# A change to a kernel

A Trainium2 kernel in raw Bass. Each change is traced through the code before it is run; then its result is given, and at the end why.

## The inputs

From the reference program:

~~~python
D_MODEL = 1024
BATCH = 1
SEQ = 512
DEPTH = 1
HEAD_DIM = 64
BRANCH_W = D_MODEL // 4
N_BRANCH = 4
N_HEADS = BRANCH_W // HEAD_DIM
SC_K = 3
SB_BLOCK = 128
SSM_GROUPS = 2
SSM_STATE = 64
SSM_CONV_K = 4
SSM_CHUNK = 256
SSM_CONV_DIM = BRANCH_W + 2 * SSM_GROUPS * SSM_STATE
MOBA_BLOCK = 256
MOBA_TOPK = 3
MOBA_QCHUNK = 128
SEQ_MULTIPLE = 256
FFN_HIDDEN = ((8 * D_MODEL + 3 * 256 - 1) // (3 * 256)) * 256
RMS_EPS = 1e-6
W_A_IN = 3 * BRANCH_W
W_B_IN = 3 * BRANCH_W
W_C_IN = BRANCH_W + SSM_CONV_DIM + N_HEADS
W_D_IN = 3 * BRANCH_W
W_G_IN = N_BRANCH * D_MODEL
IN_SPLITS = [W_A_IN, W_A_IN + W_B_IN, W_A_IN + W_B_IN + W_C_IN,
             W_A_IN + W_B_IN + W_C_IN + W_D_IN]
N_IN = W_A_IN + W_B_IN + W_C_IN + W_D_IN + W_G_IN
CHUNK = 64
EPS = 1e-6
ATT_HEADS = 16
ATT_KV_HEADS = 2
ATT_GROUP = ATT_HEADS // ATT_KV_HEADS
ATT_WIDTH = ATT_HEADS * HEAD_DIM
KV_WIDTH = ATT_KV_HEADS * HEAD_DIM
WINDOW = 128
WINDOW_CHUNKS = WINDOW // CHUNK
ROPE_THETA = 500000.0
def setup_inputs(seed=0):
    out = dict(first_inputs(seed))
    for name, value in second_inputs(seed + 1).items():
        if name != "x":
            out[name + "_2"] = value
    return out
def setup_inputs(seed=0):
    import zlib
    import numpy as np
    out = dict(_drawn_inputs(seed))
    spreads = {}
    factors = {'ssm_conv_b': 4.486,
     'ssm_norm_g': 6.155,
     'norm2_g': 4.616,
     'final_g': 2.75,
     'norm_g_2': 3.039,
     'b_merge_2': 24.563,
     'att_sinks_2': 64.0,
     'sg_b_2': 2.889,
     'sg_ln_g_2': 8.0,
     'sg_ln_b_2': 28.96}
    for name, (base, spread) in spreads.items():
        noise = np.random.default_rng([zlib.crc32(name.encode()), seed]).standard_normal(out[name].shape)
        drawn = base * np.exp(spread * noise) if base else spread * noise
        out[name] = __import__('jax').numpy.asarray(drawn.astype(out[name].dtype))
    for name, factor in factors.items():
        out[name] = (out[name] * factor).astype(out[name].dtype)
    return out
~~~

## The kernel

This version passes the check below. Parts that the changes do not touch are left out, as marked.

~~~python
import numpy as np
import concourse.bass as bass
from concourse import mybir
from contextlib import ExitStack
SEQ, DM = 512, 1024
P = 128
KD = DM // P
TT = SEQ // P
HEADS, DH = 4, 64
BW = HEADS * DH
FFN = 2816
FT = FFN // P
# ... lines 13 to 15 left out
UC = 256
# ... lines 17 to 26 left out
PAR = {}
_at = 0
for _n, _w in (("g1", 8), ("ca", 6), ("cw", 16), ("cb", 4), ("ng", 2), ("dsk", 2), ("g2", 8), ("fg", 8),
               ("ng2", 8), ("bm", 16), ("fg2", 8), ("sink", 16), ("dtb", 4), ("alog", 4),
               ("eps", 1)):
    PAR[_n] = (_at, _w)
    _at += _w
NPAR = _at
REG = [(0, 512), (512, 384), (896, 256), (1152, 128)]
RBANK = [(0, 0), (1, 0), (2, 0), (1, 384)]
QREG = [(1152, 128), (896, 256), (512, 384), (0, 512)]
QBANK = [(1, 384), (2, 0), (1, 0), (0, 0)]
BANKS = [(0, 512, 0), (1, 512, 512), (2, 256, 0)]
RUNS = [(0, 0, 0, 512), (1, 0, 512, 384), (2, 0, 896, 256), (1, 384, 1152, 128)]
def build_program(nc, x, par, cst1, cst2a, cst2b, w_in, w_branch, w_o, w_gu, w_down, w_in2, sg_w, sg_b, ln_g,
                  ln_b, w_ao, w_so, w_o2, out):
    f32, f32r = mybir.dt.float32, mybir.dt.float32r
    ALU, ACT = mybir.AluOpType, mybir.ActivationFunctionType
    AX = mybir.AxisListType
    EXP_LN, EXP_TANH = "natural_log_exp_and_others", "exp_and_others"
    ctx = ExitStack()
    with ctx:
        base = (nc.sbuf_base + 31) // 32 * 32
        def place(name, shape, kb, dt=f32):
            return nc.alloc_sbuf_tensor_at(name, shape, dt, offset=base + int(kb * KB))
        sems = {}
        def sem(name):
            if name not in sems:
                sems[name] = ctx.enter_context(nc.semaphore(name))
            return sems[name]
        raw = place("raw", [P, 2, 8, UC], 0)
        whi = place("whi", [P, 2, 8, UC], 16, f32r)
        wlo = place("wlo", [P, 2, 8, UC], 32, f32r)
# ... lines 60 to 62 left out
        xT = place("xT", [P, KD, SEQ], 60)
        hh = place("hh", [P, KD, SEQ], 76, f32r)
        hl = place("hl", [P, KD, SEQ], 92, f32r)
        c1 = place("c1", [P, 1024], 108)
        prm = place("prm", [P, NPAR], 112)
# ... lines 68 to 77 left out
        U0 = Z0 + 32
        mh = place("mh", [P, KD, SEQ], U0, f32r)
        ml = place("ml", [P, KD, SEQ], U0 + 16, f32r)
        xs = place("xs", [P, 2, SEQ], U0)
        bm = place("bmat", [P, SEQ], U0 + 4)
        cm = place("cmat", [P, SEQ], U0 + 6)
        sz = place("sz", [P, 2, SEQ], U0 + 8)
        xdt = place("xdt", [P, TT, BW], U0 + 12)
# ... lines 86 to 91 stand in the diff
        ydh = place("ydh", [P, 2, SEQ], U0, f32r)
        ydl = place("ydl", [P, 2, SEQ], U0 + 4, f32r)
        qb = place("qb", [P, 2, SEQ], Z0 + 64)
        kb = place("kb", [P, 2, SEQ], Z0 + 68)
        vb = place("vb", [P, TT, BW], Z0 + 72)
# ... lines 97 to 102 left out
        dec = place("dec", [P, 1280], T0 + 9)
        stl = place("stl", [P, 1280], T0 + 4)
        stsp = place("stsp", [P, 1280], T0 + 9)
        mp = place("mp", [P, 1280], T0 + 4)
        mpt = place("mpt", [P, 1280], T0 + 9)
# ... lines 108 to 112 left out
        acc0 = place("acc0", [P, SEQ], Z0)
        sq0 = place("sq0", [P, 2, SEQ], Z0 + 2)
# ... lines 115 to 119 left out
        acc2 = place("acc2", [P, SEQ], Z0 + 34)
# ... lines 121 to 167 left out
        ones = c1[:, 256:384]
# ... lines 169 to 171 left out
        def pcol(name, i, n=1):
            return prm[:, PAR[name][0] + i:PAR[name][0] + i + n]
# ... lines 174 to 183 left out
        fgng = sml[:, 124:132]
# ... lines 185 to 196 left out
        G = [ctx.enter_context(nc.psum_tensor(f"gemm{i}", [P, 512], f32)) for i in range(4)]
        M = [ctx.enter_context(nc.psum_tensor(f"mix{i}", [P, 512], f32)) for i in range(4)]
        STEPS, W_PER = KD * TT, 6
        def za_tile(m):
# ... lines 201 to 206 stand in the diff
        ORDER = (0, 2, 3, 1)
        N_B = 16
# ... lines 209 to 212 left out
        for part in FFN_PARTS:
# ... lines 214 to 224 left out
        def tiles_before(n):
            return 2 * n + 2 * min(max(n - n_b0, 0), N_B)
# ... lines 227 to 232 left out
        def _(sp):
            sp.dma_start(ident, cst1[:, 0:P]).then_inc(sem("start_in"), 16)
            sp.dma_start(prm[:, :], par).then_inc(sem("start_in"), 16)
            def load_x(q):
                sp.dma_start(xtm[:, :, q * 256:(q + 1) * 256],
                             x[:, q * 256:(q + 1) * 256].rearrange("(t p) c -> p t c", p=P)).then_inc(sem(f"x_in{q}"), 16)
            def load(n, src, dst=None):
# ... lines 240 to 246 stand in the diff
                load(n, cols(w_in, c, UC))
                if n == 0:
                    for q in range(4):
                        load_x(q)
                    sp.dma_start(c1[:, P:], cst1[:, P:]).then_inc(sem("c1_in"), 16)
                if n == 1:
                    sp.dma_start(wdt[:, :, :], cols(w_in, IN_DT, HEADS)).then_inc(sem("wdt_in"), 16)
            def stream(n0, count, sources):
                with sp.Fori(0, count // 2) as i:
                    for j in range(2):
                        u, slot = 2 * i + j, (n0 + j) % 2
# ... lines 258 to 264 stand in the diff
                return lambda u, slot: (cols(w, u * UC + c0, UC, k0, k), dst[:, slot, at:at + k])
            def both(*of):
                return lambda u, slot: [f(u, slot) for f in of]
            for q, br in enumerate(ORDER):
                stream(n_b0 + 4 * q, 4, both(tiles_of(w_in, IN_G + br * DM), tiles_of(w_branch[br], 0, 0, 2, raw_b)))
            stream(n_c0, 4, both(tiles_of(w_o, 0)))
            sp.wait_ge(sem("tile_done"), tiles_before(n_c0))
            sp.dma_start(cs2[:, :, :], cst2a.rearrange("p (a s) -> p a s", a=2)).then_inc(sem("c2_in"), 16)
            sp.dma_start(lng[:, :], ln_g.partition_broadcast(P)).then_inc(sem("c2_in"), 16)
            sp.dma_start(lnb[:, :], ln_b.partition_broadcast(P)).then_inc(sem("c2_in"), 16)
            sp.wait_ge(sem("m_lo"), KD)
            sp.dma_start(perm[:, :], cst2b).then_inc(sem("c2_in"), 16)
            sp.dma_start(bsb[:, :, :].rearrange("p g i -> p (g i)"), sg_b.partition_broadcast(P)).then_inc(sem("c2_in"), 16)
            for n0, part, h0 in ffn_units:
                stream(n0, part, lambda u, slot: [(cols(w_gu, (u + h0) * P + c, P), raw[:, slot, :, at:at + P])
                                                  for c, at in ((0, 0), (FFN, P))])
                half = part // 2
# ... lines 282 to 285 left out
            sp.wait_ge(sem("tile_done"), tiles_before(n_e0))
            sp.dma_start(sgw[:, :, :], sg_w.rearrange("g i j -> i g j")).then_inc(sem("sgw_in"), 16)
            def stream_pairs(n0, first, second):
                with sp.Fori(0, 4) as p:
                    for j, (w, c0) in enumerate((first, second)):
# ... lines 291 to 297 stand in the diff
            stream_pairs(n_ga, (w_in2, I2_GA), (w_ao, 0))
# ... lines 299 to 301 left out
            for t in range(TT):
                if t == 1:
                    sp.wait_ge(sem("out_act"), 1)
                else:
                    sp.wait_ge(sem("out_dve"), max(t, 1))
                sp.dma_start(out[t * P:(t + 1) * P, :], ot[:, t, :]).then_inc(sem("o_out"), 16)
            sp.wait_ge(sem("o_out"), 64)
        @block.gpsimd
# ... lines 310 to 319 stand in the diff
                        for s in range(2):
                            rest(2 * i + n0 + s, (n0 + s) % 2, with_b)
                if (n1 - n0) % 2:
# ... lines 323 to 326 left out
        MIX = {11: [("dt",)], 12: [("dtT",)], 13: [("xsT",)], 14: [("acs",)], 15: [("cb", 0)], 16: [("mh1", 0)],
               17: [("mh2", 0), ("mh1", 1)], 18: [("mh2", 1)], 19: [("cb", 1), ("mh1", 2)],
               20: [("mh2", 2), ("mh1", 3)], 21: [("mh2", 3)], 22: [("mn", 0)], 23: [("mn", 1)]}
        for h in range(HEADS):
            for slots, st in (((25 + 2 * h, 26 + 2 * h, 27 + 2 * h), "mo"), ((34 + 3 * h, 36 + 3 * h, 37 + 3 * h), "st")):
                for i, at in enumerate(slots):
                    step = (f"{st}{i + 1}", h)
                    if i == 2:
# ... lines 335 to 340 stand in the diff
        @block.tensor
        def _(pe):
            mm = nc.tensor.matmul
            def gemm_fm(T, n, s, xh, xl, kts, col, first, whi_=whi, wlo_=wlo, hook=None, ready=None, turn=None):
                bank = G[T % 4] if isinstance(T, int) else G[T[1]]
                Tv = T if isinstance(T, int) else T[0]
                if not isinstance(T, int) or T >= 4:
                    pe.wait_ge(sem("tile_free"), Tv - 3)
# ... lines 349 to 352 left out
                half = (3 * kts // 2 + 1) // 2
                for k in range(kts):
# ... lines 355 to 359 left out
                    w = whi_[:, s, k, col:col + P]
                    mm(bank[:, :], w, xh[:, k, :], start=(k == 0), stop=False)
# ... lines 362 to 369 stand in the diff
            def gemm_tm(T, n, c0, w_cols, per_bank, hook=None):
# ... lines 371 to 377 stand in the diff
                    for k in range(KD):
                        w, tok = slice(c0, c0 + w_cols), slice(t * P, (t + 1) * P)
                        mm(o, hh[:, k, tok], whi[:, s, k, w], start=(k == 0), stop=False)
                        mm(o, hl[:, k, tok], whi[:, s, k, w], start=False, stop=False)
# ... lines 382 to 431 left out
            def st_cb(g):
                pe.wait_ge(sem("silu"), 4)
                if g == 0:
                    pe.wait_ge(sem("dtv_read"), 1)
                    pe.wait_ge(sem("xdt"), 2)
# ... lines 437 to 443 left out
            def st_mh1(h):
# ... lines 445 to 450 left out
                for m in range(TT):
                    for part in (adtb, adtb_l):
                        last = mm(M[3][:, m * P:SEQ], part[:, m, :], upper_r[:, 0:SEQ - m * P],
                                  start=(m == 0 and part is adtb), stop=(m == TT - 1 and part is adtb_l))
                last.then_inc(sem("acsb_ps"), 1)
            def st_mh2(h):
# ... lines 457 to 467 stand in the diff
                    pe.wait_ge(sem("yrstd"), g)
                mm(M[1][:, :], ones, msq[:, g, :], start=True, stop=True).then_inc(sem("ysum_ps"), 1)
            def st_mo1(h):
                if h == 0:
                    pe.wait_ge(sem("tile_free"), tiles_before(9))
# ... lines 473 to 483 stand in the diff
                for n in (0, 1, 3, 2):
                    b, o = RBANK[n]
                    for c in range(n, TT):
# ... lines 487 to 512 stand in the diff
                pe.wait_ge(sem("st_lo"), h + 1)
                for n in (0, 1, 3, 2):
                    b, o = RBANK[n]
                    a, w = REG[n]
# ... lines 517 to 519 left out
                    for m in range(n + 1, TT):
                        a, w = REG[m]
                        for part in (st_h, st_l):
                            last = mm(M[b][:, o + (m - n) * P:o + REG[n][1]], tri[:, P:], part[:, a:a + w],
                                      start=False, stop=(m == TT - 1 and part is st_l))
# ... lines 525 to 536 stand in the diff
                        pe.wait_ge(sem("c1_in"), 16)
                        pe.wait_ge(sem("h_lo"), KD)
# ... lines 539 to 551 left out
            for i in range(N_B):
                n = n_b0 + i
                s = n % 2
                yhi, ylo = ((yh[0], yl[0]), (yh[1], yl[1]), (ydh, ydl), (yh[0], yl[0]))[i // 4]
                for j in range(2):
# ... lines 557 to 563 stand in the diff
                unit_fm(n_c0 + p, mh, ml, ready=None if p else ("m_lo", 0))
            for f, (n0, part, h0) in enumerate(ffn_units):
# ... lines 566 to 572 stand in the diff
                    for s in range(2):
                        n = 2 * i + n0 + s
                        for j in range(2):
                            b = (tiles_before(n0) + 2 * s + j) % 4
                            gemm_fm((4 * i + tiles_before(n0) + 2 * s + j, b), n, (n0 + s) % 2, hh, hl, KD, j * P, j == 0)
                for p in range(4):
                    unit_fm(n0 + part + p, ah, al, part, ready=None if p else ("act_lo", h0))
            T = tiles_before(n_e0)
# ... lines 581 to 587 stand in the diff
                for t in range(TT):
                    last = nc.tensor.transpose(M[2][:, t * P:(t + 1) * P], R[:, t * P:(t + 1) * P], ident)
# ... lines 590 to 594 left out
            def turn_keys():
                pe.wait_ge(sem("rcol_read"), 1)
                pe.wait_ge(sem("tile_free"), tiles_before(n_e0) + 2)
# ... lines 598 to 702 left out
                        after=lambda j: turn_out(2 * p + j - 1) if 2 * p + j else None)
            turn_out(KD - 1)
# ... lines 705 to 711 stand in the diff
            def split(n, i=0):
                if n >= N_UNITS:
# ... lines 714 to 721 left out
                fn(a(whi), a(raw), ACT.Copy).then_inc(sem("hi_done"), 1)
            links = [0]
            def link(ins):
                links[0] += 1
                ins.then_inc(sem("act_link"), 1)
                act.wait_ge(sem("act_link"), links[0])
# ... lines 728 to 735 left out
            for m in range(KD):
                act.wait_ge(sem("xT_ps"), m + 1)
                fn(hh[:, m, :], (G + M)[m][:, :], ACT.Copy, scale=pcol("g1", m)).then_inc(sem("h_hi"), 1)
# ... lines 739 to 766 left out
            def st_mh1(h):
                act.wait_ge(sem("seg"), h + 1)
                fn(dec[:, :], dec[:, :], ACT.Exp).then_inc(sem("decay"), 1)
            def st_mn(g):
# ... lines 771 to 775 left out
                fn(yh[1][:, g, :], sz[:, g, :], ACT.Copy).then_inc(sem("yc_hi"), 1)
            def st_mo1(h):
# ... lines 778 to 785 left out
            def st_mo2(h):
                act.wait_ge(sem("mo_t"), h + 1)
                if h >= 1:
                    act.wait_ge(sem("mo_o"), h)
                for b, c, a, w in (RUNS[0], RUNS[2]):
                    fn(mpt[:, a:a + w], M[b][:, c:c + w], ACT.Copy).then_inc(sem("mo_pt"), 1)
                for b, c, a, w in (RUNS[1], RUNS[3]):
# ... lines 793 to 801 stand in the diff
                act.preload_act_table_set(EXP_LN)
                act.wait_ge(sem("st_z"), h + 1)
                if h >= 1:
                    act.wait_ge(sem("st_o"), h)
# ... lines 806 to 809 left out
                fn(stl[:, :], stl[:, :], ACT.Exp, scale=-1.0).then_inc(sem("st_exp"), 1)
                act.wait_ge(sem("st_exp"), h + 1)
                fn(stl[:, :], stl[:, :], ACT.Ln, bias=1.0).then_inc(sem("st_ln"), 1)
# ... lines 813 to 816 left out
                fn(st_h[:, :], stsp[:, :], ACT.Copy).then_inc(sem("st_hi"), 1)
            def st_st2(h):
                act.wait_ge(sem("st_arg"), h + 1)
# ... lines 820 to 828 stand in the diff
                    fn(msq[:, h // 2, :], sz[:, h // 2, :], ACT.Square).then_inc(sem("y_sq"), 1)
            stages["mh2"] = st_mh2
            for n in range(N_A):
                for j in range(2):
# ... lines 833 to 835 left out
                    if 0 <= i < 6:
                        if i >= 1:
                            act.wait_ge(sem("silu"), i)
                        if i >= 4:
                            act.wait_ge(sem("tile_free"), tiles_before(5) + i - 3)
# ... lines 841 to 845 left out
                    if n == 2 and j == 1:
                        for f in range(2):
                            act.wait_ge(sem("ya"), f + 1)
                            fn(yh[0][:, f, :], xa[:, f, :], ACT.Copy).then_inc(sem("ya_hi"), 1)
                        fn(upper_r[:, :], upper, ACT.Copy).then_inc(sem("rounded_consts"), 1)
                    run_mix(stages, 2 * n + j)
            for i in range(N_B):
                n = n_b0 + i
                for j in range(2):
# ... lines 855 to 857 left out
                    act.wait_ge(sem("tile_free"), tiles_before(n) + 2 * j + 1)
                    sigmoid(gt[:, t % 2, :], gt[:, t % 2, :], 0.5).then_inc(sem("gate"), 1)
                    if i // 4 == 3:
                        m = t - 24
                        act.wait_ge(sem("m_sum"), m + 1)
                        fn(mh[:, m, :], merged[:, m, :], ACT.Copy, scale=0.5).then_inc(sem("m_hi"), 1)
                    run_mix(stages, 24 + t)
            for p in range(4):
                for j in range(2):
# ... lines 867 to 869 left out
                    act.wait_ge(sem("tile_free"), tiles_before(n_c0) + m + 1)
                    if m >= 2:
                        act.wait_ge(sem("acc0"), m - 1)
# ... lines 873 to 879 stand in the diff
                    for j in range(2):
                        n = n0 + j
                        split(n + 1, i)
                        act.wait_ge(sem("tile_free"), 4 * i + tiles_before(n) + 1)
# ... lines 884 to 889 left out
                for m in range(KD):
# ... lines 891 to 893 left out
                    act.wait_ge(sem("tile_free"), tiles_before(n) + m % 2 + 1)
                    if m >= 2:
                        act.wait_ge(sem("acc2"), m - 1)
                    fn(sq1[:, m % 2, :], xT[:, m, :], ACT.Square)
                    fn(sq2[:, m % 2, :], xT[:, m, :], ACT.Square, scale=pcol("fg", m)).then_inc(sem("sq12"), 1)
# ... lines 899 to 905 stand in the diff
            fn(r1[:, :], r1[:, :], ACT.Exp, scale=-0.5).then_inc(sem("r1"), 1)
# ... lines 907 to 945 left out
                act.wait_ge(sem("tile_free"), T)
# ... lines 947 to 951 left out
                act.wait_ge(sem("tile_free"), tiles_before(n_qz + m // 2 * 2 + 1) + m % 2 + 1)
# ... lines 953 to 981 left out
                act.wait_ge(sem("tile_free"), tiles_before(n_vs + 4))
# ... lines 983 to 993 left out
                                act.wait_ge(sem("tile_free"), tiles_before(n0 + 2 * p) + j + 1)
# ... lines 995 to 1001 left out
            for p in range(4):
                n = n_uz + 2 * p
                split(n + 1)
                for j in range(2):
                    act.wait_ge(sem("tile_free"), tiles_before(n) + j + 1)
                    fn(ub[:, j, :], ub[:, j, :], ACT.Gelu).then_inc(sem("u_act"), 1)
                split(n + 2)
                for j in range(2):
                    act.wait_ge(sem("tile_free"), tiles_before(n + 1) + j + 1)
                    fn(zb[:, j, :], zb[:, j, :], ACT.Silu).then_inc(sem("zs_act"), 1)
                for j in range(2):
                    m = 2 * p + j
                    act.wait_ge(sem("sg"), m + 1)
                    fn(sgh[:, m, :], sgt[:, j, :], ACT.Copy).then_inc(sem("sg_hi"), 1)
# ... lines 1016 to 1021 left out
            for p in range(4):
                split(n_o2 + p + 1)
                for j in range(2):
                    m = 2 * p + j
                    act.wait_ge(sem("tile_free"), tiles_before(n_o2) + m + 1)
                    if m >= 2:
                        act.wait_ge(sem("acc3"), m - 1)
                    fn(sq3[:, m % 2, :], xT[:, m, :], ACT.Square).then_inc(sem("sq3"), 1)
# ... lines 1030 to 1036 stand in the diff
            fn(ot[:, 1, :], ot[:, 1, :], ACT.Copy, scale=rcol[:, 1:2]).then_inc(sem("out_act"), 1)
        @block.vector
        def _(dve):
            v = nc.vector
            tt, ts, stt = v.tensor_tensor, v.tensor_scalar, v.scalar_tensor_tensor
            links = [0]
            def link(ins):
                links[0] += 1
                ins.then_inc(sem("dve_link"), 1)
                dve.wait_ge(sem("dve_link"), links[0])
            def tile_ready(T):
                dve.wait_ge(sem("tile_done"), T + 1)
            def scaled(T, dst, scale=None):
# ... lines 1050 to 1054 left out
                ins.then_inc(sem("tile_free"), 1)
                dve.wait_ge(sem("tile_free"), T + 1)
            def scaled_tm(T, dsts, w):
# ... lines 1058 to 1060 left out
                last.then_inc(sem("tile_free"), 1)
# ... lines 1062 to 1134 left out
            def st_xsT():
                for b in range(2):
# ... lines 1137 to 1142 left out
                    last.then_inc(sem("xdt"), 1)
# ... lines 1144 to 1152 left out
            def st_mh1(h):
                dve.wait_ge(sem("acsb_ps"), h + 1)
                if h >= 1:
                    dve.wait_ge(sem("y_ps"), h)
# ... lines 1157 to 1162 left out
                if h + 1 < HEADS:
                    spread(h + 1)
                dve.wait_ge(sem("decay"), h + 1)
# ... lines 1166 to 1176 stand in the diff
                stt(out=sz[:, g, :], in0=sz[:, g, :], scalar=pcol("ng", g), in1=mrs[:, g, :], op0=ALU.mult, op1=ALU.mult)\
                    .then_inc(sem("yn"), 1)
                dve.wait_ge(sem("yc_hi"), g + 1)
                tt(yl[1][:, g, :], sz[:, g, :], as_f32(yh[1][:, g, :]), ALU.subtract).then_inc(sem("yc_lo"), 1)
            def st_mo1(h):
                dve.wait_ge(sem("mo_s"), h + 1)
# ... lines 1183 to 1196 left out
                for c in range(TT):
                    a, w = QREG[c]
# ... lines 1199 to 1208 stand in the diff
                dve.wait_ge(sem("st_ln"), h + 1)
                for b, c, a, w in RUNS:
                    last = stt(out=stsp[:, a:a + w], in0=M[b][:, c:c + w], scalar=0.0, in1=stl[:, a:a + w], op0=ALU.max, op1=ALU.add)
# ... lines 1212 to 1218 left out
                tt(st_l[:, :], stsp[:, :], as_f32(st_h[:, :]), ALU.subtract).then_inc(sem("st_lo"), 1)
            def st_st2(h):
# ... lines 1221 to 1226 left out
                for a, _ in REG:
                    last = tt(stl[:, a:a + P], stl[:, a:a + P], u_strict, ALU.mult)
                last.then_inc(sem("st_w"), 1)
            def st_st3(h):
# ... lines 1231 to 1237 stand in the diff
                    if n == 0:
                        scaled(T, xa[:, j, :])
                    elif n == 1:
                        scaled(T, bgate[:, j, :])
                    elif n == 2:
                        scaled(T, cbuf[:, j, 2:])
                        if j == 1:
                            for f in range(2):
                                conv_a(f)
                            for f in range(2):
                                dve.wait_ge(sem("ya_hi"), f + 1)
                                tt(yl[0][:, f, :], xa[:, f, :], as_f32(yh[0][:, f, :]), ALU.subtract).then_inc(sem("ya_lo"), 1)
# ... lines 1250 to 1267 left out
            for i in range(N_B):
                n, br = n_b0 + i, i // 4
                for j in range(2):
# ... lines 1271 to 1273 left out
                    tt(g, G[T % 4][:, :], R[:, :], ALU.mult).then_inc(sem("tile_free"), 1)
                    dve.wait_ge(sem("gate"), t + 1)
                    tile_ready(T + 1)
                    if br == 0:
                        stt(out=merged[:, m, :], in0=g, scalar=1.0, in1=G[(T + 1) % 4][:, :], op0=ALU.add, op1=ALU.mult)\
                            .then_inc(sem("tile_free"), 1)
                    else:
                        stt(out=g, in0=g, scalar=1.0, in1=G[(T + 1) % 4][:, :], op0=ALU.add, op1=ALU.mult)\
                            .then_inc(sem("tile_free"), 1)
                        dve.wait_ge(sem("tile_free"), T + 2)
                        last = tt(merged[:, m, :], merged[:, m, :], g, ALU.add)
                        if br == 3:
                            last.then_inc(sem("m_sum"), 1)
                            for mm_ in ([m - 1] if m else []) + ([m] if m == KD - 1 else []):
                                dve.wait_ge(sem("m_hi"), mm_ + 1)
                                stt(out=ml[:, mm_, :], in0=merged[:, mm_, :], scalar=0.5, in1=as_f32(mh[:, mm_, :]),
                                    op0=ALU.mult, op1=ALU.subtract).then_inc(sem("m_lo"), 1)
# ... lines 1291 to 1293 left out
            def accumulate(acc, sq, m, name):
                if m == 0:
                    v.tensor_copy(acc[:, :], sq[:, 0, :]).then_inc(sem(name), 1)
                else:
                    dve.wait_ge(sem(name), m)
                    tt(acc[:, :], acc[:, :], sq[:, m % 2, :], ALU.add).then_inc(sem(name), 1)
            def add_residual(T, m):
                tile_ready(T)
# ... lines 1302 to 1312 stand in the diff
                    T, s = tiles_before(n0 + j), (n0 + j) % 2
# ... lines 1314 to 1316 left out
                    tt(fg_t[:, s, :], G[T % 4][:, :], R[:, :], ALU.mult).then_inc(sem("tile_free"), 1)
                    dve.wait_ge(sem("tile_done"), 4 * i + T + 2)
                    tt(fu_t[:, s, :], G[(T + 1) % 4][:, :], R[:, :], ALU.mult).then_inc(sem("tile_free"), 1)
                    dve.wait_ge(sem("tile_free"), 4 * i + T + 2)
# ... lines 1321 to 1325 left out
                    tt(flat(al), fu_t[:, s, :], as_f32(flat(ah)), ALU.subtract).then_inc(sem("act_lo"), 1)
            for f, (n0, part, h0) in enumerate(ffn_units):
# ... lines 1328 to 1331 left out
                if f < len(FFN_PARTS) - 1:
                    with dve.Fori(0, 2) as i:
                        for q in range(4):
                            tile = xT[:, bass.ds(4 * i + q, 1), :].rearrange("p a s -> p (a s)")
                            dve.wait_ge(sem("tile_done"), 4 * i + T0 + q + 1)
                            tt(tile, tile, G[(T0 + q) % 4][:, :], ALU.add).then_inc(sem("tile_free"), 1)
                    dve.wait_ge(sem("tile_free"), T0 + KD)
# ... lines 1339 to 1350 stand in the diff
            tt(r2[:, :], M[1][:, :], r2[:, :], ALU.mult).then_inc(sem("n3_var"), 1)
# ... lines 1352 to 1358 left out
            tt(rope_q[:, 0, :], G[T % 4][:, :], R[:, :], ALU.mult).then_inc(sem("tile_free"), 1)
            tile_ready(T + 1)
            tt(wpt[:, 0, :], G[(T + 1) % 4][:, :], R[:, :], ALU.mult).then_inc(sem("tile_free"), 1)
# ... lines 1362 to 1461 left out
                                .then_inc(sem("tile_free"), 1)
# ... lines 1463 to 1476 left out
                    last.then_inc(sem("tile_free"), 1)
                    dve.wait_ge(sem("tile_free"), T + 1)
# ... lines 1479 to 1512 left out
                            tt(y2[:, m, :], G[T % 4][:, :], buf[:, j, :], ALU.mult).then_inc(sem("tile_free"), 1)
                            dve.wait_ge(sem("tile_free"), T + 1)
                        else:
                            tt(buf[:, j, :], G[T % 4][:, :], buf[:, j, :], ALU.mult).then_inc(sem("tile_free"), 1)
                            dve.wait_ge(sem("tile_free"), T + 1)
# ... lines 1518 to 1545 left out
                dve.wait_ge(sem("tile_free"), T + 1)
# ... lines 1547 to 1555 left out
def constants():
# ... lines 1557 to 1562 left out
    half = 8
# ... lines 1564 to 1568 left out
    swap = np.zeros((P, P), f)
# ... lines 1570 to 1577 left out
def kernel(x, norm1_g, w_in, conv_a_w, ssm_conv_w, ssm_conv_b, ssm_dt_bias, ssm_a_log, ssm_d, ssm_norm_g, w_branch,
# ... lines 1579 to 1582 left out
    col = lambda a: np.asarray(a).reshape(-1, P).T
    row = lambda a: np.broadcast_to(np.asarray(a).reshape(1, -1), (P, np.asarray(a).size))
# ... lines 1585 to 1588 left out
        np.full((P, 1), EPS, np.float32)], axis=1))
# ... lines 1590 to 1604 left out
~~~

## The check

Each version is built for the chip and then run in the instruction-level simulator with its race detector on. The run must end, and the outputs must be finite and agree with the reference within bounds. A version can fail by a data race, a semaphore race, a deadlock, NaN or inf, wrong values, a read of memory that it has not written, or a refusal by the build. The simulator fills memory that was never written with NaN and refuses most reads of bytes that still belong to an earlier tile. The race detector takes semaphore waits and drains, with what follows from them, as order. Queue order serves between TensorE's matmuls and transposes, except in the row-tile case below; on another engine it does not order a compute instruction's write after an earlier compute instruction's read, whatever the distance. It also counts as data races, when nothing orders them, two engines on one PSUM bank and 32-partition quadrant, reads included; two matmuls from different row tiles of one tiling mode into one bank and quadrant; and two Pool instructions in which different Q7 cores both read or both write the same 16 partitions, the cores being counted from each operand's start partition. A wait on an engine's compute instruction covers its earlier compute instructions. Most reads of SBUF or PSUM bytes last written under another tensor's name are refused, padding included.

## Change 1, to the kernel above

~~~diff
--- before.py
+++ after.py
@@ -86,6 +86,8 @@
         qd = place("qd", [P, 2, SEQ], U0 + 16)
         kd = place("kd", [P, 2, SEQ], U0 + 20)
         vd = place("vd", [P, TT, BW], U0 + 24)
+        qs = place("qs", [P, 2, SEQ], U0 + 8)
+        ks = place("ks", [P, 2, SEQ], U0 + 12)
         adtb = place("adtb", [P, TT, P], U0 + 28, f32r)
         adtb_l = place("adtb_l", [P, TT, P], U0 + 30, f32r)
         upper_r = place("upper_r", [P, SEQ], Z0 + 4, f32r)
@@ -201,6 +203,15 @@
             return za[:, m % 4, :] if m < 6 else za_last[:, m - 6, :]
         def as_f32(ap):
             return ap.bitcast(f32)
+        def outer(row):
+            return row.rearrange("p (c q) -> p c q", q=P)[:, 0::3, :]
+        def halves(bank, row):
+            return (outer(row), outer(bank[0:64, :])), (row[:, P:3 * P], bank[64:P, P:3 * P])
+        def head_rows(h):
+            return slice(64 * (h % 2), 64 * (h % 2) + 64)
+        def array_halves(h, q, k):
+            own, other = head_rows(h), head_rows(h + 1)
+            return (q[own, h // 2, :], k[own, h // 2, :]), (qs[other, h // 2, :], ks[other, h // 2, :])
         def cols(w, c0, n, k0=0, k=KD):
             return w[k0 * P:(k0 + k) * P, bass.ds(c0, n)].rearrange("(k p) c -> p k c", p=P)
         N_A = 12
@@ -240,7 +251,7 @@
                 sp.dma_start(raw[:, n % 2] if dst is None else dst, src).then_inc(sem(f"raw_in{n % 2}"), 16)
             def slot_free(n):
                 if n >= 2:
-                    sp.wait_ge(sem("lo_done"), n - 1)
+                    sp.wait_ge(sem("lo_done"), 2 * (n - 1))
             a_cols = (IN_XA, IN_BG, IN_CG, IN_X, IN_BC, IN_Z, IN_QD, IN_KD, IN_VD, IN_QB, IN_KB, IN_VB)
             for n, c in enumerate(a_cols):
                 slot_free(n)
@@ -258,7 +269,7 @@
                         parts = sources(u, slot)
                         for src, _ in parts:
                             sp.lower_val(src.offset * 4)
-                        sp.wait_ge(sem("lo_done"), u + (n0 - 1))
+                        sp.wait_ge(sem("lo_done"), 2 * u + 2 * (n0 - 1))
                         for src, dst in parts:
                             sp.dma_start(dst, src).then_inc(sem(f"raw_in{slot}"), 16)
             def tiles_of(w, c0, k0=0, k=KD, dst=raw, at=0):
@@ -291,7 +302,7 @@
                         slot = (n0 + j) % 2
                         src = cols(w, p * UC + c0, UC)
                         sp.lower_val(src.offset * 4)
-                        sp.wait_ge(sem("lo_done"), 2 * p + (n0 + j - 1))
+                        sp.wait_ge(sem("lo_done"), 4 * p + 2 * (n0 + j - 1))
                         sp.dma_start(raw[:, slot], src).then_inc(sem(f"raw_in{slot}"), 16)
             stream_pairs(n_qz, (w_in2, I2_Q), (w_in2, I2_ZA))
             stream(n_vs, 4, both(tiles_of(w_in2, I2_VS)))
@@ -310,10 +321,14 @@
         def _(pool):
             def rest(n, s, with_b=False):
                 pool.wait_ge(sem("hi_done"), n + 1)
-                a = lambda t: t[:, s].rearrange("p k c -> p (k c)")
                 if with_b:
+                    a = lambda t: t[:, s].rearrange("p k c -> p (k c)")
                     nc.gpsimd.tensor_tensor(a(wlo_b), a(raw_b), as_f32(a(whi_b)), ALU.subtract)
-                nc.gpsimd.tensor_tensor(a(wlo), a(raw), as_f32(a(whi)), ALU.subtract).then_inc(sem("lo_done"), 1)
+                for j in range(2):
+                    for k in (0, 4):
+                        a = lambda t: t[:, s, k:k + 4, j * P:(j + 1) * P]
+                        last = nc.gpsimd.tensor_tensor(a(wlo), a(raw), as_f32(a(whi)), ALU.subtract)
+                    last.then_inc(sem("lo_done"), 1)
             def rests(n0, n1, with_b=False):
                 if (n1 - n0) // 2:
                     with pool.Fori(0, (n1 - n0) // 2) as i:
@@ -335,6 +350,8 @@
                         MIX.setdefault(at, []).insert(0, step)
                     else:
                         MIX.setdefault(at, []).append(step)
+        for st, at in enumerate((24, 33)):
+            MIX.setdefault(at, []).append(("swap", st))
         def run_mix(stages, slot):
             for name, *args in MIX.get(slot, []):
                 stages[name](*args)
@@ -362,8 +379,8 @@
                     mm(bank[:, :], w, xl[:, k, :], start=False, stop=False)
                     if hook and k == half - 1:
                         hook()
-                if first:
-                    pe.wait_ge(sem("lo_done"), n + 1)
+                if whi_ is whi:
+                    pe.wait_ge(sem("lo_done"), 2 * n + 1 + col // P)
                 for k in range(kts):
                     last = mm(bank[:, :], wlo_[:, s, k, col:col + P], xh[:, k, :], start=False, stop=(k == kts - 1))
                 last.then_inc(sem("tile_done"), 1)
@@ -371,7 +388,7 @@
                 bank, s = G[T % 4], n % 2
                 pe.wait_ge(sem("tile_free"), T - 3)
                 pe.wait_ge(sem("hi_done"), n + 1)
-                pe.wait_ge(sem("lo_done"), n + 1)
+                pe.wait_ge(sem("lo_done"), 2 * n + 2)
                 for i in range(per_bank):
                     t = i if per_bank == TT else (T % 2) * per_bank + i
                     o = bank[:, i * w_cols:(i + 1) * w_cols]
@@ -457,11 +474,9 @@
                 pe.wait_ge(sem("mt"), h + 1)
                 if h % 2 == 0:
                     pe.wait_ge(sem("cbs"), h // 2 + 1)
-                o = M[0][64 * (h % 2):64 * (h % 2) + 64, :]
-                for n, (a, w) in enumerate(REG):
-                    last = mm(o[:, n * P:SEQ], xdt[:, n, h * DH:(h + 1) * DH], dec[:, a:a + w],
-                              start=(n == 0), stop=(n == TT - 1))
-                last.then_inc(sem("y_ps"), 1)
+                if h >= 1:
+                    pe.wait_ge(sem("y_read"), h)
+                attend(M[0], xdt, dec, h, "y_ps")
             def st_mn(g):
                 pe.wait_ge(sem("y_sq"), g + 1)
                 if g:
@@ -473,11 +488,12 @@
                     pe.wait_ge(sem("yc_lo"), 2)
                 else:
                     pe.wait_ge(sem("mo_pt"), 3 * h)
-                r, t = slice(64 * (h % 2), 64 * (h % 2) + 64), h // 2
-                for c in (3, 2, 0, 1):
+                pe.wait_ge(sem("swapped"), 64)
+                x, y = array_halves(h, qd, kd)
+                for c, (q, k) in ((3, x), (2, y), (0, y), (1, x)):
                     b, o = QBANK[c]
                     w = (c + 1) * P
-                    last = mm(M[b][:, o:o + w], qd[r, t, c * P:(c + 1) * P], kd[r, t, 0:w], start=True, stop=True)
+                    last = mm(M[b][:, o:o + w], q[:, c * P:(c + 1) * P], k[:, 0:w], start=True, stop=True)
                 last.then_inc(sem("mo_s"), 1)
             def st_mo2(h):
                 pe.wait_ge(sem("mo_p"), h + 1)
@@ -487,26 +503,33 @@
                         a = QREG[c][0] + n * P
                         last = nc.tensor.transpose(M[b][:, o + (c - n) * P:o + (c - n + 1) * P], mp[:, a:a + P], ident)
                 last.then_inc(sem("mo_t"), 1)
-            def attend(o, v, probs, h, done):
+            def attend(bank, v, probs, h, done):
                 for n, (a, w) in enumerate(REG):
-                    last = mm(o[:, n * P:SEQ], v[:, n, h * DH:(h + 1) * DH], probs[:, a:a + w],
-                              start=(n == 0), stop=(n == TT - 1))
+                    vals = v[:, n, h * DH:(h + 1) * DH]
+                    if n == 0:
+                        last = mm(outer(bank[0:64, :]), vals, outer(probs[:, 0:SEQ]), start=True, stop=False)
+                    else:
+                        last = mm(bank[0:64, 3 * P:SEQ], vals, probs[:, a + w - P:a + w], start=False, stop=(n == TT - 1))
+                    if n < 3:
+                        q0, q1 = max(n, 1), 3
+                        mm(bank[64:P, q0 * P:q1 * P], vals, probs[:, a + (q0 - n) * P:a + (q1 - n) * P], start=(n == 0), stop=(n == 2))
                 last.then_inc(sem(done), 1)
             def st_mo3(h):
                 pe.wait_ge(sem("mo_pt"), 3 * h + 3)
-                if h == 2:
-                    pe.wait_ge(sem("yd_lo"), 1)
-                attend(M[3][64 * (h % 2):64 * (h % 2) + 64, :], vd, mpt, h, "mo_o")
+                if h >= 1:
+                    pe.wait_ge(sem("yd_lo"), h)
+                attend(M[3], vd, mpt, h, "mo_o")
             def st_st1(h):
                 if h == 0:
                     pe.wait_ge(sem("tile_free"), tiles_before(12))
-                    pe.wait_ge(sem("yd_lo"), 2)
+                    pe.wait_ge(sem("yd_lo"), HEADS)
                 else:
                     pe.wait_ge(sem("st_arg"), h)
-                r, t = slice(64 * (h % 2), 64 * (h % 2) + 64), h // 2
-                for n in (0, 1, 3, 2):
+                pe.wait_ge(sem("swapped"), 128)
+                x, y = array_halves(h, qb, kb)
+                for n, (q, k) in ((0, x), (1, y), (3, y), (2, x)):
                     b, o = RBANK[n]
-                    last = mm(M[b][:, o:o + REG[n][1]], kb[r, t, n * P:(n + 1) * P], qb[r, t, n * P:SEQ], start=True, stop=True)
+                    last = mm(M[b][:, o:o + REG[n][1]], k[:, n * P:(n + 1) * P], q[:, n * P:SEQ], start=True, stop=True)
                 last.then_inc(sem("st_z"), 1)
             def st_st2(h):
                 pe.wait_ge(sem("rounded_consts"), 2)
@@ -525,12 +548,12 @@
                 last.then_inc(sem("st_b"), 1)
             def st_st3(h):
                 pe.wait_ge(sem("st_w"), h + 1)
-                if h == 2:
-                    pe.wait_ge(sem("yb_lo"), 1)
-                attend(M[3][64 * (h % 2):64 * (h % 2) + 64, :], vb, stl, h, "st_o")
+                if h >= 1:
+                    pe.wait_ge(sem("yb_lo"), h)
+                attend(M[3], vb, stl, h, "st_o")
             stages = {"dt": st_dt, "dtT": st_dtT, "xsT": st_xsT, "acs": st_acs, "cb": st_cb, "mh1": st_mh1, "mh2": st_mh2,
                       "mn": st_mn, "mo1": st_mo1, "mo2": st_mo2, "mo3": st_mo3, "st1": st_st1, "st2": st_st2,
-                      "st3": st_st3}
+                      "st3": st_st3, "swap": lambda st: None}
             for n in range(N_A):
                 def after(j, n=n):
                     if n == 0 and j == 1:
@@ -557,7 +580,7 @@
                     T = tiles_before(n) + 2 * j
                     gemm_fm(T, n, s, hh, hl, KD, j * P, j == 0)
                     if i % 4 == 0 and j == 0:
-                        pe.wait_ge(sem(("ya_lo", "yc_lo", "yd_lo", "yb_lo")[i // 4]), 2)
+                        pe.wait_ge(sem(("ya_lo", "yc_lo", "yd_lo", "yb_lo")[i // 4]), (2, 2, HEADS, HEADS)[i // 4])
                     gemm_fm(T + 1, n, s, yhi, ylo, 2, j * P, False, whi_b, wlo_b)
                     run_mix(stages, 24 + 2 * i + j)
             for p in range(4):
@@ -566,7 +589,7 @@
                 if f == 0:
                     gemm_fm(tiles_before(n0), n0, n0 % 2, hh, hl, KD, 0, True, ready=("h2_lo", 0))
                     pe.wait_ge(sem("acc0"), KD)
-                    mm(M[0][:, :], ones, acc0[:, :], start=True, stop=True).then_inc(sem("n2_ps"), 1)
+                    mm(M[0][:, :], ones, acc0[:, :], start=True, stop=True).then_inc(sem("norm_ps"), 1)
                     gemm_fm(tiles_before(n0) + 1, n0, n0 % 2, hh, hl, KD, P, False)
                     unit_fm(n0 + 1)
                 with pe.Fori(1 if f == 0 else 0, part // 2) as i:
@@ -581,7 +604,7 @@
             gemm_fm(T, n_e0, n_e0 % 2, hh, hl, KD, 0, True, ready=("h3_lo", 0))
             pe.wait_ge(sem("acc2"), KD)
             mm(M[0][:, :], ones, acc1[:, :], start=True, stop=True)
-            mm(M[1][:, :], ones, acc2[:, :], start=True, stop=True).then_inc(sem("n3_ps"), 1)
+            mm(M[1][:, :], ones, acc2[:, :], start=True, stop=True).then_inc(sem("norm_ps"), 1)
             gemm_fm(T + 1, n_e0, n_e0 % 2, hh, hl, KD, P, False)
             def turn_rows():
                 pe.wait_ge(sem("R3"), 1)
@@ -705,7 +728,7 @@
             pe.wait_ge(sem("acc3"), KD)
             for t in range(TT):
                 last = mm(M[0][:, t:t + 1], acc3[:, t * P:(t + 1) * P], ones[:, 0:1], start=True, stop=True)
-            last.then_inc(sem("n4_ps"), 1)
+            last.then_inc(sem("norm_ps"), 1)
         @block.scalar
         def _(act):
             fn = nc.scalar.activation
@@ -793,9 +816,10 @@
                     last = fn(mpt[:, a:a + w], M[b][:, c:c + w], ACT.Copy)
                 last.then_inc(sem("mo_pt"), 1)
             def out_hi(bank, done, dst, name, h):
-                if h % 2:
-                    act.wait_ge(sem(done), h + 1)
-                    fn(dst[:, h // 2, :], bank[:, :], ACT.Copy).then_inc(sem(name), 1)
+                act.wait_ge(sem(done), h + 1)
+                for part, acc in halves(bank, dst[head_rows(h), h // 2, :]):
+                    last = fn(part, acc, ACT.Copy)
+                last.then_inc(sem(name), 1)
             def st_mo3(h):
                 out_hi(M[3], "mo_o", ydh, "yd_hi", h)
             def st_st1(h):
@@ -820,9 +844,19 @@
                 fn(stl[:, :], stl[:, :], ACT.Exp).then_inc(sem("st_we"), 1)
             def st_st3(h):
                 out_hi(M[3], "st_o", yh[0], "yb_hi", h)
+            def st_swap(st):
+                if st == 0:
+                    act.wait_ge(sem("yc_lo"), 2)
+                    act.wait_ge(sem("tile_free"), tiles_before(8))
+                else:
+                    act.wait_ge(sem("mo_s"), HEADS)
+                    act.wait_ge(sem("tile_free"), tiles_before(11))
+                for half, whole in ((qs, (qd, qb)[st]), (ks, (kd, kb)[st])):
+                    for to in (0, 64):
+                        act.dma_start(half[to:to + 64, :, :], whole[64 - to:P - to, :, :]).then_inc(sem("swapped"), 16)
             none = lambda *a: None
             stages = {"dt": none, "dtT": st_dtT, "xsT": none, "acs": none, "cb": st_cb, "mh1": st_mh1, "mh2": none, "mn": st_mn,
-                      "mo1": st_mo1, "mo2": st_mo2, "mo3": st_mo3, "st1": st_st1, "st2": st_st2, "st3": st_st3}
+                      "mo1": st_mo1, "mo2": st_mo2, "mo3": st_mo3, "st1": st_st1, "st2": st_st2, "st3": st_st3, "swap": st_swap}
             def st_mh2(h):
                 if h % 2:
                     act.wait_ge(sem("y_mid"), h // 2 + 1)
@@ -873,7 +907,7 @@
                     fn(sq0[:, m % 2, :], xT[:, m, :], ACT.Square).then_inc(sem("sq0"), 1)
                     fn(hh[:, m, :], xT[:, m, :], ACT.Copy, scale=pcol("g2", m)).then_inc(sem("h2_hi"), 1)
             act.preload_act_table_set(EXP_LN)
-            act.wait_ge(sem("n2_ps"), 1)
+            act.wait_ge(sem("norm_ps"), 1)
             rsqrt(R[:, :], M[0][:, :], DM).then_inc(sem("R2"), 1)
             for f, (n0, part, h0) in enumerate(ffn_units):
                 with act.Fori(0, part // 2) as i:
@@ -899,7 +933,7 @@
                     fn(hh[:, m, :], xT[:, m, :], ACT.Copy, scale=fgng[:, m:m + 1]).then_inc(sem("h3_hi"), 1)
             split(n_e0 + 1)
             act.preload_act_table_set(EXP_LN)
-            act.wait_ge(sem("n3_ps"), 1)
+            act.wait_ge(sem("norm_ps"), 2)
             link(fn(r1[:, :], M[0][:, :], ACT.Ln, scale=1.0 / DM, bias=pcol("eps", 0)))
             fn(r2[:, :], r1[:, :], ACT.Exp, scale=-1.0).then_inc(sem("r1_sq"), 1)
             act.wait_ge(sem("r1_sq"), 1)
@@ -1030,7 +1064,7 @@
                     if m >= 1:
                         copy_out(m - 1)
             copy_out(KD - 1)
-            act.wait_ge(sem("n4_ps"), 1)
+            act.wait_ge(sem("norm_ps"), 3)
             rsqrt(rcol, M[0][:, 0:TT], DM).then_inc(sem("R4"), 1)
             act.wait_ge(sem("R4"), 1)
             act.wait_ge(sem("o_copied"), KD)
@@ -1166,11 +1200,15 @@
                 dve.wait_ge(sem("cbs"), h // 2 + 1)
                 tt(dec[:, :], dec[:, :], cbs[:, :], ALU.mult).then_inc(sem("mt"), 1)
             def st_mh2(h):
+                f = h // 2
+                dve.wait_ge(sem("y_ps"), h + 1)
+                r = head_rows(h)
+                for part, acc in halves(M[0], xs[r, f, :]):
+                    last = stt(out=part, in0=part, scalar=prm[r, PAR["dsk"][0] + f:PAR["dsk"][0] + f + 1], in1=acc, op0=ALU.mult, op1=ALU.add)
+                last.then_inc(sem("y_read"), 1)
                 if h % 2 == 0:
                     return
-                f = h // 2
-                dve.wait_ge(sem("y_ps"), h + 1)
-                link(stt(out=xs[:, f, :], in0=xs[:, f, :], scalar=pcol("dsk", f), in1=M[0][:, :], op0=ALU.mult, op1=ALU.add))
+                dve.wait_ge(sem("y_read"), h + 1)
                 tt(sz[:, f, :], xs[:, f, :], sz[:, f, :], ALU.mult).then_inc(sem("y_mid"), 1)
             def st_mn(g):
                 dve.wait_ge(sem("yrstd"), g + 1)
@@ -1199,10 +1237,12 @@
                     last = ts(mp[:, a:a + w], mp[:, a:a + w], mrl[:, c:c + 1], None, ALU.mult)
                 last.then_inc(sem("mo_p"), 1)
             def out_lo(hi_name, dst_h, dst_l, name, h):
-                if h % 2:
-                    f = h // 2
-                    dve.wait_ge(sem(hi_name), f + 1)
-                    tt(dst_l[:, f, :], M[3][:, :], as_f32(dst_h[:, f, :]), ALU.subtract).then_inc(sem(name), 1)
+                f, r = h // 2, head_rows(h)
+                dve.wait_ge(sem(hi_name), h + 1)
+                his = halves(M[3], as_f32(dst_h[r, f, :]))
+                for (low, acc), (high, _) in zip(halves(M[3], dst_l[r, f, :]), his):
+                    last = tt(low, acc, high, ALU.subtract)
+                last.then_inc(sem(name), 1)
             def st_mo3(h):
                 out_lo("yd_hi", ydh, ydl, "yd_lo", h)
             def st_st1(h):
@@ -1231,7 +1271,7 @@
                 out_lo("yb_hi", yh[0], yl[0], "yb_lo", h)
             none = lambda *a: None
             stages = {"dt": st_dt, "dtT": st_dtT, "xsT": st_xsT, "acs": st_acs, "cb": st_cb, "mh1": st_mh1, "mh2": st_mh2, "mn": st_mn,
-                      "mo1": st_mo1, "mo2": none, "mo3": st_mo3, "st1": st_st1, "st2": st_st2, "st3": st_st3}
+                      "mo1": st_mo1, "mo2": none, "mo3": st_mo3, "st1": st_st1, "st2": st_st2, "st3": st_st3, "swap": none}
             for n in range(N_A):
                 for j in range(2):
                     T = tiles_before(n) + j
@@ -1302,11 +1342,11 @@
                 tt(xT[:, m, :], xT[:, m, :], G[T % 4][:, :], ALU.add).then_inc(sem("tile_free"), 1)
             for m in range(KD):
                 add_residual(tiles_before(n_c0) + m, m)
-                dve.wait_ge(sem("sq0"), m + 1)
-                accumulate(acc0, sq0, m, "acc0")
                 dve.wait_ge(sem("h2_hi"), m + 1)
                 stt(out=hl[:, m, :], in0=xT[:, m, :], scalar=pcol("g2", m), in1=as_f32(hh[:, m, :]),
                     op0=ALU.mult, op1=ALU.subtract).then_inc(sem("h2_lo"), 1)
+                dve.wait_ge(sem("sq0"), m + 1)
+                accumulate(acc0, sq0, m, "acc0")
             dve.wait_ge(sem("R2"), 1)
             def hidden_pair(i, n0, h0, before):
                 for j in range(2):
@@ -1339,12 +1379,12 @@
                     continue
                 for m in range(KD):
                     add_residual(T0 + m, m)
+                    dve.wait_ge(sem("h3_hi"), m + 1)
+                    stt(out=hl[:, m, :], in0=xT[:, m, :], scalar=fgng[:, m:m + 1], in1=as_f32(hh[:, m, :]),
+                        op0=ALU.mult, op1=ALU.subtract).then_inc(sem("h3_lo"), 1)
                     dve.wait_ge(sem("sq12"), m + 1)
                     accumulate(acc1, sq1, m, "acc1")
                     accumulate(acc2, sq2, m, "acc2")
-                    dve.wait_ge(sem("h3_hi"), m + 1)
-                    stt(out=hl[:, m, :], in0=xT[:, m, :], scalar=fgng[:, m:m + 1], in1=as_f32(hh[:, m, :]),
-                        op0=ALU.mult, op1=ALU.subtract).then_inc(sem("h3_lo"), 1)
             dve.wait_ge(sem("acc1"), KD)
             link(v.memset(rope_t[:, :, :], 0.0))
             dve.wait_ge(sem("r1_sq"), 1)
~~~

### Trace

1. Hunks in order.
- New `qs` at U0+8 and `ks` at U0+12, 4 KiB each, over `sz` and `xdt`.
- Helpers `outer`, `halves`, `head_rows`, `array_halves`.
- Three SP waits on `lo_done` doubled.
- Pool `rest`: one subtract becomes four, two `lo_done` increments per unit.
- `MIX` gains `swap` at slots 24 and 33.
- `gemm_fm` waits `lo_done` at `2n+1+col//P`; `gemm_tm` at `2n+2`.
- `st_mh2` uses `attend` on M[0], with new `y_read`.
- `st_mo1` and `st_st1` take operands from both partition halves and wait `swapped`.
- `attend` writes M[b][0:64] and M[b][64:128]; waits on `yd_lo`, `yb_lo` become per head.
- `n2_ps`, `n3_ps`, `n4_ps` merge into `norm_ps`.
- ACT `out_hi`, DVE `out_lo` and `st_mh2` run per head; ACT `st_swap` issues four DMAs.
- DVE swaps the order of `hl` and `accumulate`.

2. `lo_done` counts. Unit n ends at 2(n+1). SP: `slot_free(2)` waits 2, the end of unit 0; `stream` waits 2(u+n0-1); `stream_pairs` 2(2p+n0+j-1). Each means unit n-2 fully read. PE: unit 0 waits 1 for col 0 and 2 for col P; unit 5 waits 11 and 12. One in-order engine increments. The `wlo_b` subtract precedes the first increment, which tile T waits on before tile T+1 uses `wlo_b`. The FFN layout `raw[:, slot, :, at:at + P]` with at 0 and P matches j. The counts agree.

3. Pool neighbours. The four subtracts all start at partition 0, so core k keeps partitions 16k..16k+15 throughout, and their column and k ranges are disjoint. No two cores share 16 partitions.

4. `attend` values. n=0 writes query chunks 0 and 3 to rows 0:64, and chunks 1, 2 (probs 128:384) to rows 64:128, both `start=True`. n=1 (a=512, w=384): chunk 3 is probs 768:896; lower part q0=1 reads 512:768. n=2: chunk 3 is 1024:1152; q0=2 reads 896:1024 into columns 256:384. n=3: 1152:1280. The two groups lie in quadrants 0-1 and 2-3, and the Trainium skill, "PSUM — Partial Sum Buffer", states that groups in different quadrants of a bank are independent. `last` is the n=3 matmul, which is the final one issued. `halves` reads exactly the written regions.

5. `attend` bank reuse. M[0]: head h waits `y_read` h. Head 2's attend at slot 20 follows `("cb", 1)` at slot 19; which banks `st_cb` writes and what it waits on for g=1 is left out. M[3]: `mo3` waits `yd_lo` h, which follows `yd_hi`, so ACT then DVE then PE are chained; the same holds for `yb_*`. Final waits of `HEADS` match four increments. DVE `st_mh2` has one SBUF tensor and its pointer scalar, both on rows r, so the start partitions agree; `out_lo` likewise has one SBUF input.

6. Swap 0. It writes over `sz` and `xdt`. `yc_lo` 2 follows DVE's last read of `sz`, `yc_hi` (ACT's read), and through `y_mid` and `y_ps` the last PE read of `xdt`. a_cols puts QD at 6 and KD at 7, so `tile_free` 16 covers both sources. `half[0:64]` takes `whole[64:128]`, so head rows arrive in `other`. PE waits 64, all four DMAs.

7. Swap 1 and `swapped`. ACT waits `mo_s` 4, which PE raises after passing `swapped` 64, so later increments cannot fill that wait. Slots: mo1(h) at 25, 27, 29, 31, so `mo_s` 4 arrives before slot 33; st1(0) at 34 waits 128. `tile_free` 22 covers QB (9) and KB (10). `ydh`, `ydl` occupy U0..U0+8, clear of `qs`. `mh` (U0..U0+16) is written from t=24, slot 48; the last `st1` is slot 43, and m_sum follows `yb_lo` 4 through the branch tile at i=12. No cycle and no overlap.

8. Row tiles in `st_mo1`. Each matmul has K=64; x starts at the head's own rows, y at the other 64, so x and y are different row tiles. Output is all 128 partitions. QBANK: c=0 is (1,384), c=1 (2,0), c=2 (1,0), c=3 (0,0). Order: c=3 x bank 0, c=2 y bank 1, c=0 y bank 1, c=1 x bank 2. Within one head each bank has one row tile. In `st_st1`: n=0 x bank 0, n=1 y bank 1, n=3 y bank 1, n=2 x bank 2. Same result.

9. Across heads the tile flips: bank 0 is written from rows 0:64 for h=0 and rows 64:128 for h=1. Is that pair ordered? `st_mo1(1)` waits `mo_pt` 3, which follows `mo_t` 1, a PE increment issued after `mo_s` 1 and so covering it. `st_st1(h)` waits `st_arg` h, taken by name to follow `st_b`; its increment line is left out. `st_st1(0)` waits `yd_lo` 4, which follows `mo_o` 4. The full-height transposes of `mo2` follow `mo_p`, hence `mo_s`. These waits order the tiles.

10. `mo_pt` 3h: three increments per head (two in the first loop, one after the second), unchanged and consistent with `3 * h + 3`.

11. Head output into `ydh` over `xs`. `out_hi` now writes at h=0 (slot 27) instead of h=1. It follows `mo_o` 1, after `yc_lo` 2, so `xs`, `bmat` readers before that point are done. `yh[0]` is now written at st3(0), slot 37 (t=13). Is branch A still reading it? Its tiles are i=0..3, t=0..7; `st_o` 1 is a later PE increment and covers those matmuls. `yl[0]` follows via `yb_hi`. For `mo3`, PE's M[3] write at h=0 follows `yc_lo` 2, after the `acsb_ps` readers.

12. `norm_ps`. Only PE increments, in order: values 1, 2, 3. The first lies outside the `Fori`, under `if f == 0`, which is taken once. ACT waits 1, 2, 3. Does DVE read M[1] under the removed name? The diff shows it waiting `r1_sq`, which follows `norm_ps` 2.

13. DVE reorder. `stt` reads `xT[:, m]` just after `add_residual` wrote it, but waits `h2_hi` m+1, which ACT raises after `tile_free` for that tile. `h2_hi` comes after `sq0` on ACT, so no cycle arises: ACT's `acc0` m-1 wait is met in DVE's trip m-2. The `h3_hi` loop is the same shape. The stt now precedes `acc0` KD, so PE's wait also covers it.

14. Weighing. Counts, values and swaps close on printed lines. The riskiest new accesses are the mixed row-tile matmuls, closed by the bank assignment in QBANK/RBANK and `pe.wait_ge(sem("mo_pt"), 3 * h)`, and the swap over `sz`/`xdt`, closed by `act.wait_ge(sem("yc_lo"), 2)`. The remaining doubt lies in `st_cb`'s omitted lines against M[0]. The version is forecast to pass.

Verdict before the run: it passes the check (chance of passing: 76 in 100).

### Result

The version passed the check. It also gave the right result on a Trainium2 chip.

## Why change 1 passed

A near version failed with a data race:

~~~text
PsumBankConflict: PSUM bank conflict (core 0): PE WRITE(mix2) and the earlier PE WRITE(mix2) both use PSUM bank 6, partitions 0-31, and nothing orders them: the earlier instruction is PE instruction #886 and engine PE is only synchronized with PE instructions through #848. PSUM collision: two Tensor Engine matmuls from different row tiles (stationary operands at SBUF partitions 64 and 0, tiling mode 64x128) write the same PSUM bank quadrant (partitions 0-127 and 0-127) without ordering. The PE array runs different row tiles of one tiling mode concurrently; on trn2 this is NRT error 1004 (PSUM_COLLISION) at 4 or more fp32 columns per matmul and silently wrong sums at 1-2 columns.
[cut]
~~~

From that version to this one:

~~~diff
--- before.py
+++ after.py
@@ -34,8 +34,9 @@
 NPAR = _at
 REG = [(0, 512), (512, 384), (896, 256), (1152, 128)]
-RBANK = [(0, 0), (1, 0), (2, 0), (2, 256)]
+RBANK = [(0, 0), (1, 0), (2, 0), (1, 384)]
 QREG = [(1152, 128), (896, 256), (512, 384), (0, 512)]
-QBANK = [(2, 256), (2, 0), (1, 0), (0, 0)]
-RUNS = [(0, 0, 0, 512), (1, 0, 512, 384), (2, 0, 896, 384)]
+QBANK = [(1, 384), (2, 0), (1, 0), (0, 0)]
+BANKS = [(0, 512, 0), (1, 512, 512), (2, 256, 0)]
+RUNS = [(0, 0, 0, 512), (1, 0, 512, 384), (2, 0, 896, 256), (1, 384, 1152, 128)]
 def build_program(nc, x, par, cst1, cst2a, cst2b, w_in, w_branch, w_o, w_gu, w_down, w_in2, sg_w, sg_b, ln_g,
                   ln_b, w_ao, w_so, w_o2, out):
@@ -490,5 +491,5 @@
                 pe.wait_ge(sem("swapped"), 64)
                 x, y = array_halves(h, qd, kd)
-                for c, (q, k) in ((3, x), (1, y), (2, y), (0, x)):
+                for c, (q, k) in ((3, x), (2, y), (0, y), (1, x)):
                     b, o = QBANK[c]
                     w = (c + 1) * P
@@ -527,5 +528,5 @@
                 pe.wait_ge(sem("swapped"), 128)
                 x, y = array_halves(h, qb, kb)
-                for n, (q, k) in ((0, x), (2, y), (1, y), (3, x)):
+                for n, (q, k) in ((0, x), (1, y), (3, y), (2, x)):
                     b, o = RBANK[n]
                     last = mm(M[b][:, o:o + REG[n][1]], k[:, n * P:(n + 1) * P], q[:, n * P:SEQ], start=True, stop=True)
@@ -812,6 +813,7 @@
                 for b, c, a, w in (RUNS[0], RUNS[2]):
                     fn(mpt[:, a:a + w], M[b][:, c:c + w], ACT.Copy).then_inc(sem("mo_pt"), 1)
-                b, c, a, w = RUNS[1]
-                fn(mpt[:, a:a + w], M[b][:, c:c + w], ACT.Copy).then_inc(sem("mo_pt"), 1)
+                for b, c, a, w in (RUNS[1], RUNS[3]):
+                    last = fn(mpt[:, a:a + w], M[b][:, c:c + w], ACT.Copy)
+                last.then_inc(sem("mo_pt"), 1)
             def out_hi(bank, done, dst, name, h):
                 act.wait_ge(sem(done), h + 1)
~~~

The change takes score operands from both partition halves through `array_halves`, so `x` and `y` are different row tiles. The check's rule, the message and the Trainium skill, "PSUM — Partial Sum Buffer", agree that different row tiles of one tiling mode may not write one bank and quadrant when nothing orders them; TensorE queue order does not serve.

The near version broke this. Its `QBANK = [(2, 256), (2, 0), (1, 0), (0, 0)]` with `((3, x), (1, y), (2, y), (0, x))` sends c=1 from `y` and c=0 from `x` into M[2], with no wait between them. For h=0, `y` starts at partition 64 and `x` at 0. This fits the message: two writes to `mix2`, stationary operands at partitions 64 and 0. The pair is likely that one; `st_st1` had the same fault at n=2 and n=3.

Here the 128-column block sits at `(1, 384)`, and `((3, x), (2, y), (0, y), (1, x))` gives banks 0, 1, 1, 2: both writes to M[1] come from `y`. `((0, x), (1, y), (3, y), (2, x))` does the same with `RBANK`. When the halves flip for the next head, `pe.wait_ge(sem("mo_pt"), 3 * h)` and `pe.wait_ge(sem("st_arg"), h)` stand in front. Before the change both stages used one slice `r` per head.

The trace in hindsight. The forecast was right. Step 8 decided it: one row tile per bank within a head, the point on which the near version failed; step 9 closed the flip across heads. Step 5 left `st_cb` against M[0] open; the pass settles it for the check. Steps that rested on left-out lines include step 9 on the `st_arg` chain, step 6 on the lines that write `qd` and `kd` before `tile_free` reaches 16, step 7 on the lines that write `qb` and `kb` before `tile_free` reaches 22 and on the definition of `t` in ACT's branch loop, and step 11 on M[3]'s `acsb_ps` readers.

To carry over. When a change feeds matmuls from different partition halves, list the PSUM bank and the operand start partition of each matmul. Check that two row tiles of one tiling mode never share a bank and quadrant unless a wait that covers the earlier matmul, or an explicit drain, lies between them, within a loop and across its trips.
